# A change to a kernel

A Trainium2 kernel in raw Bass. Each change is traced through the code before it is run; then its result is given, and at the end why.

## The inputs

From the reference program:

~~~python
D_MODEL = 2048
BATCH = 1
SEQ = 256
DEPTH = 1
DEC_BATCH = 8
DEC_SEQ = 1
PAST_LEN = 2048
PAGE_SIZE = 128
NSA_HEADS = 16
NSA_KV_HEADS = 2
NSA_GROUP = NSA_HEADS // NSA_KV_HEADS
NSA_DH = 64
CMP_BLOCK = 32
CMP_STRIDE = 16
CMP_SPAN = CMP_BLOCK // CMP_STRIDE
CMP_HIDDEN = 64
SEL_BLOCK = 64
SEL_TOPK = 16
SEL_FORCE = 1.0e6
NSA_WINDOW = 512
DIL_PAIRS = ((128, 1), (512, 4), (2048, 16))
DIL_GROUPS = len(DIL_PAIRS)
DIL_HPG = 4
DIL_HEADS = DIL_GROUPS * DIL_HPG
DIL_DH = 128
ROPE_THETA = 500000.0
ROPE_FRACTION = 4
RMS_EPS = 1e-6
D_FF = ((8 * D_MODEL + 3 * 256 - 1) // (3 * 256)) * 256
Q_BLOCK = 128
NEG_INF = -1e30
NSA_Q_W = NSA_HEADS * NSA_DH
NSA_KV_W = 3 * 2 * NSA_KV_HEADS * NSA_DH
NSA_GATE_W = 3 * NSA_HEADS
DIL_QKV_W = 3 * DIL_HEADS * DIL_DH
MERGE_W = 2 * D_MODEL
PROJ_W = NSA_Q_W + NSA_KV_W + NSA_GATE_W + DIL_QKV_W + MERGE_W
DIL_OUT_W = DIL_HPG * DIL_DH
kernel_name = 'adaln_nsa_dilated_parallel_decoder_step'
~~~

The reference program's inputs, by name, type and shape:

~~~text
x_prompt: float32 [1, 256, 2048]
x_sample: float32 [8, 1, 2048]
cache_cmp_kv: float32 [1, 160, 128, 2, 2, 64]
cache_sel_kv: float32 [1, 160, 128, 2, 2, 64]
cache_win_kv: float32 [1, 8, 512, 2, 2, 64]
cache_dil1_kv: float32 [1, 8, 128, 2, 4, 128]
cache_dil2_kv: float32 [1, 8, 512, 2, 4, 128]
cache_dil3_kv: float32 [1, 8, 2048, 2, 4, 128]
page_table: int32 [8, 16]
c_prompt: float32 [1, 2048]
c_sample: float32 [8, 2048]
w_ada: float32 [1, 2048, 12288]
b_ada: float32 [1, 12288]
norm1_g: float32 [1, 2048]
w_in: float32 [1, 2048, 10544]
cmp_w1: float32 [1, 2, 32, 64, 64]
cmp_w2: float32 [1, 2, 64, 64]
cmp_pe: float32 [1, 2, 32, 64]
w_br_nsa: float32 [1, 1024, 2048]
w_br_dil: float32 [1, 512, 2048]
w_out: float32 [1, 2048, 2048]
norm2_g: float32 [1, 2048]
w_gate: float32 [1, 2048, 5632]
w_up: float32 [1, 2048, 5632]
w_down: float32 [1, 5632, 2048]
normf_g: float32 [2048]
~~~

## The kernel

This version passes the check below. Parts that the changes do not touch are left out, as marked.

~~~python
from contextlib import ExitStack
import numpy as np
import concourse.bass as bass
import concourse.mybir as mybir
from concourse.alu_op_type import AluOpType as ALU
F32 = mybir.dt.float32
F32R = mybir.dt.float32r
I32 = mybir.dt.int32
U32 = mybir.dt.uint32
ACT = mybir.ActivationFunctionType
AX = mybir.AxisListType
P = 128
D = 2048
KT = D // P
RD = 32
TP, B = 256, 8
T = TP + B
QT = TP // P
PAST, PAGE = 2048, 128
NPG = PAST // PAGE
H, KVH, DH = 16, 2, 64
G = H // KVH
BLK, STRIDE, SELB, TOPK = 32, 16, 64, 16
NBP = TP // STRIDE - 1
# ... lines 25 to 28 left out
NG, HG, DD = 3, 4, 128
DHEADS = NG * HG
# ... lines 31 to 37 left out
CW = 256
SLOT = KT * CW
NEG = -1e30
SC_N, SC_D = DH ** -0.5, DD ** -0.5
EPS = 1e-6
CONST = {}
# ... lines 44 to 50 left out
    CONST[_n] = (_c, _w)
    _c += _w
CONST_W = _c
CONST_P = CONST[S0][0]
CONST_A = CONST["cos_nsa"][0]
# ... lines 56 to 66 left out
        half = rd // 2
# ... lines 68 to 70 left out
        for base in range(0, P, dh):
# ... lines 72 to 81 left out
    add = [np.where(m, 0.0, NEG) for m in ok]
# ... lines 83 to 88 left out
    row = np.arange(P)
# ... lines 90 to 120 left out
        self.sem, self.seen, self.marks, self.n = sem, seen, {}, 0
    def mark(self, *key, by=1):
        self.n += by
        if key:
            assert key not in self.marks, key
            self.marks[key] = self.n
        return self.sem, by
    def at(self, *key):
        if self.seen is None:
            return self.sem, 1
        return self.sem, self.seen[key]
    def last(self):
        return self.sem, self.n
# ... lines 134 to 149 left out
def program(nc, i_, o_, ctx, seen):
    signals = {}
    def sem(name):
        return ctx.enter_context(nc.semaphore(name))
# ... lines 154 to 156 left out
    WORDS = 53192
    mem_at = -(-nc.sbuf_base // 32) * 32
    mem = ctx.enter_context(nc.sbuf_tensor("mem", [P, WORDS], F32))
# ... lines 160 to 165 left out
    def part(words, at=None):
        a = top[0] if at is None else at
        if at is None:
            top[0] += -(-words // 8) * 8
        assert a + words <= WORDS, (a + words, WORDS)
        return mem[:, a:a + words]
    c_all = part(CONST_P)
    def const(name):
        c, w = CONST[name]
        if c < CONST_P:
            return c_all[:, c:c + w]
        return before_c if name == "before" else c_sample[:, c - CONST_P:c - CONST_P + w]
    ident, ones = const("ident"), const("ones")
# ... lines 179 to 185 left out
    rstd0 = top[0]
    rstd = part(T)
    tmp = part(4 * T).rearrange("p (j t) -> p j t", t=T)
    oN0 = top[0]
    oN = part(8 * T).rearrange("p (j t) -> p j t", t=T)
    oD = part(4 * T).rearrange("p (j t) -> p j t", t=T)
# ... lines 192 to 194 left out
    def slot(s, k=KT, n=CW):
        a = ring0 + s * SLOT if s < 3 else fourth
        return piece(a, SLOT, F32)[:, 0:k * n].rearrange("p (k n) -> p k n", n=n)
    qk0 = top[0]
    qK = part(G * T).rearrange("p (j t) -> p j t", t=T)
    kT = part(3 * T).rearrange("p (j t) -> p j t", t=T)
    dqk0 = top[0]
    dqk = part(2 * DHEADS * T).rearrange("p (j t) -> p j t", t=T)
    tmN = part(QT * 6 * P).rearrange("p (q j f) -> p q j f", q=QT, j=6)
    tmV0 = top[0]
    tmV = part(QT * DHEADS * P).rearrange("p (q j f) -> p q j f", q=QT, j=DHEADS)
    tmS = part(30 * P).rearrange("p (j f) -> p j f", f=P)
    gates = part(QT * 48).rearrange("p (q j) -> p q j", q=QT)
# ... lines 208 to 212 left out
    w2 = part(2 * 64).rearrange("p (s e) -> p s e", e=64)
    peT = part(32)
    cmp_all = mem[:, CMP0:top[0]]
    assert top[0] == CMP0 + CMP_W
    peb = part(2)
# ... lines 218 to 226 stand in the diff
    cbsh = mem[:, ctop:ctop + 508]
    chid = mem[:, ctop + 508:ctop + 1016]
# ... lines 229 to 234 stand in the diff
        def take(self, words):
            a = self.a
            self.a += words
            assert self.a <= self.end, (self.a, self.end)
            return a
    def at(a, words):
# ... lines 241 to 247 stand in the diff
    qz = at(z_tmv.take(DHEADS * 64), DHEADS * 64).rearrange("p (j x) -> p j x", x=64)
# ... lines 249 to 268 left out
    S = [at(z_qk.take(SW), SW), at(z_const.take(SW), SW)]
# ... lines 270 to 301 left out
    ADA_PARTS, ADA_K = 6, 2
    ADA_STEPS = KT // ADA_K
    NA = ADA_PARTS * ADA_STEPS
    ADA_FIRST = 3
    NA1 = ADA_FIRST * ADA_STEPS
    def ada_slot(a):
        return a % 3 if a < NA1 else (a - NA1) % 3
    def ada_banks(part_):
        return (bank[3], bank[1]) if part_ < ADA_FIRST else (bank[6], bank[7])
# ... lines 311 to 325 left out
    c_rows = mem[:, region:region + D]
    c_sig = facA.rearrange("p j c -> p (j c)")
    x_tm = mem[:, region + 2 * D:region + 4 * D].rearrange("p (q f) -> p q f", q=QT)
# ... lines 329 to 335 stand in the diff
    def first_page(b):
        return first_pages[0 if b == 0 else 1 + (b - 1) % 2]
    kv_new = mem[:, spare:spare + 2 * B * P]
# ... lines 339 to 341 left out
    runs = ctx.enter_context(nc.sbuf_tensor("runs", [P, B], U32))
    bank = [ctx.enter_context(nc.psum_tensor(f"bank{n}", [P, 512], F32)) for n in range(8)]
    const_loaded = sem("const_loaded")
    pe_, act_, dve_ = signal("pe_step"), signal("act_step"), signal("dve_step")
    outs_stored = signal("outs_stored")
    stage_stored = [signal(f"stage{s}_stored") for s in range(2)]
    cmp_stored, rows_stored = signal("cmp_stored"), signal("rows_stored")
# ... lines 349 to 370 left out
    w_ld = {ph: [sem(f"{ph}_loaded{s}") for s in range(4)] for ph in ("merge", "wout", "ffn", "down")}
    w_ada, w_in, w_out = i_["w_ada"][0], i_["w_in"][0], i_["w_out"][0]
    w_gate, w_up, w_down = i_["w_gate"][0], i_["w_up"][0], i_["w_down"][0]
# ... lines 374 to 379 stand in the diff
        + [(k, h) for k in ("dq", "dk", "dv") for h in range(DHEADS)]
# ... lines 381 to 388 left out
    n1_high = tiles_at((oN0, 12), (at0 + 1024 + 2 * T, 3), (rstd0, 1))
    n1_low = tiles_at((hT0, KT))
    ROPED = ("k", "q", "dq", "dk")
    TURNED = ("k", "v", "dk", "dv")
# ... lines 393 to 413 stand in the diff
        sp.dma_start(c_rows[0:1, :], i_["c_prompt"]).then_inc(c_loaded, 16)
        sp.dma_start(c_rows[1:1 + B, :], i_["c_sample"]).then_inc(c_loaded, 16)
        sp.dma_start(c_all[:, 0:CONST_A], i_["const"][:, 0:CONST_A]).then_inc(const_loaded, 16)
        sp.dma_start(x_tm, i_["x_prompt"][0].rearrange("(q p) f -> p q f", p=P)).then_inc(x_loaded, 16)
        sp.dma_start(x_ts[0:B, :], i_["x_sample"].rearrange("b o f -> (b o) f")).then_inc(x_loaded, 16)
        def ada_load(a):
            part_, step = a // ADA_STEPS, a % ADA_STEPS
# ... lines 421 to 440 left out
        for a in range(NA1, NA1 + 3):
            sp.wait_ge(*pe_.at("acc", NT - 2 if a == NA1 else NT - 1))
            ada_load(a)
# ... lines 444 to 450 stand in the diff
                sp.dma_start(before_c, i_["const"][:, before_at:CONST_W]).then_inc(order_loaded, 16)
        for b in range(B):
            sp.wait_ge(*(dve_.at("am") if b == 0 else pe_.at("s", NU - 1) if b < 3 else pe_.at("win_used", b - 3)))
            sp.dma_start(win[b % 3], i_["cache_win_kv"][0, b].rearrange("(p t) s h d -> p t (s h d)", t=4))\
                .then_inc(*win_in[b % 3].mark("use", b, by=16))
        for w in range(B, USES):
            kv, q = (w - 8) // 4, w % 4
            sp.wait_ge(*pe_.at("used", w - 4))
            for b in (2 * q, 2 * q + 1):
                for g, (_, d) in enumerate(DIL):
                    src = i_[f"cache_dil{g + 1}_kv"][0, b].rearrange("(n r) s h d -> n r s (h d)", r=d)[:, 0, kv]
                    sp.dma_start(dil_rows(kv, b, g), src)\
                        .then_inc(*slot_in[w % 4].mark(*(("use", w) if (b % 2, g) == (1, NG - 1) else ()), by=16))
        def merge_load(s, col):
# ... lines 465 to 471 stand in the diff
            merge_load(s, (C_MERGE, C_MERGE + D, 0)[s])
        with sp.Fori(1, 8) as i:
            cols = [sp.snap(i * CW + C_MERGE), sp.snap(i * CW + (C_MERGE + D))]
# ... lines 475 to 566 left out
    def _(pe):
        mm, turn = nc.tensor.matmul, nc.tensor.transpose
# ... lines 569 to 598 left out
        def ada(a):
            part_, step = a // ADA_STEPS, a % ADA_STEPS
            if step == 0 and part_ not in (0, ADA_FIRST):
                pe.wait_ge(*act_.at("ada_row", part_ - 1))
            pe.wait_ge(*ada_in[ada_slot(a)].at("w", a))
            for k in range(ADA_K):
                for j in range(4):
                    last = mm(ada_banks(part_)[0][32 * j:32 * j + 32, :], siluP[:, step * ADA_K + k, :],
                              slot(ada_slot(a), ADA_K, D)[:, k, j * 512:(j + 1) * 512],
                              start=(step == k == 0), stop=(step == ADA_STEPS - 1 and k == ADA_K - 1))
            last.then_inc(*pe_.mark("ada", a))
        def ada_turn(part_):
            pe.wait_ge(*act_.at("ada_row", part_))
# ... lines 612 to 618 stand in the diff
            if x < NX:
                b, kv, eighth = x // 4, x % 4 // 2, x % 2
# ... lines 621 to 632 left out
            if x >= 2 and x % 2 == 0:
                b, kv = (x - 2) // 4, (x - 2) % 4 // 2
# ... lines 635 to 679 left out
        for n in range(NT + 2):
# ... lines 681 to 688 left out
            if n == 13:
# ... lines 690 to 697 stand in the diff
                m = 48 if n == 0 else P
# ... lines 699 to 725 left out
        def scores(u):
            kind, qt, h = UNITS[u]
            W = P * (qt + 1)
# ... lines 729 to 740 stand in the diff
                    last = mm(z, dqk[:, g * HG + h, qt * P:(qt + 1) * P], dqk[:, DHEADS + g * HG + h, 0:W], start=True, stop=True)
                last.then_inc(*pe_.mark("s", u))
        def probs(u):
# ... lines 744 to 763 stand in the diff
            if u < NU:
# ... lines 765 to 782 stand in the diff
                pe.wait_ge(*dve_.at("mod", ADA_FIRST))
                for b2 in range(2):
                    for c in range(4):
                        mm(bank[7][32 * c:32 * c + 32, 0:NBS], qb[:, 2 * c + b2, :], kcS[:, 2 * c + b2, 0:NBS],
# ... lines 787 to 799 stand in the diff
                    .then_inc(*pe_.mark("spread"))
# ... lines 801 to 950 left out
        heads = ident.rearrange("p (h r) -> p r h", r=RD)
# ... lines 952 to 1055 left out
    def _(act):
        A, cp = nc.scalar.activation, nc.scalar.copy
# ... lines 1058 to 1064 left out
        for k in range(KT + 1):
            if k < KT and k % 2 == 0:
                act.wait_ge(*pe_.at("xT", k))
                cp(xT[:, k, :], bank[2 + k % 4][:, 0:T]).then_inc(*act_.mark("xT", k))
            if k >= 1:
                act.wait_ge(*(act_ if k % 2 else dve_).at("xT", k - 1))
                if k >= 5:
                    act.wait_ge(*dve_.at("sq", k - 5))
# ... lines 1073 to 1081 stand in the diff
        cp(peb[0:64, :], bank[1][0:64, 0:2]).then_inc(*act_.mark("peb"))
        def weights_high(n):
            if n < 2:
                act.wait_ge(*pe_.at("ada", NA1 - 1))
# ... lines 1086 to 1088 left out
            cp(chunk_piece(chunk_high(n), n, F32R), chunk_piece(chunk_low(n), n, F32)).then_inc(*act_.mark("w_high", n))
# ... lines 1090 to 1131 left out
        tiles = dict(enumerate(TILES))
# ... lines 1133 to 1186 left out
        for n in range(NT + 2):
            if n < NT:
# ... lines 1189 to 1202 left out
                cp(tmp[0:m, n % 3, :], bank[n % 4][0:m, 0:T]).then_inc(*act_.mark("raw", n))
            if n == 1:
                act.wait_ge(*pe_.at("gateT"))
                A(gates.rearrange("p q j -> p (q j)"), bank[6][:, 0:96], ACT.Sigmoid).then_inc(*act_.mark())
                A(gates8[0:B, :], bank[6][0:B, 128:176], ACT.Sigmoid).then_inc(*act_.mark("gateS"))
            if n == 10:
                act.wait_ge(*pe_.at("hid", "p"))
                cp(pbsh[0:64, :, 0:NBP], bank[6][64:128, 0:64].rearrange("p (j n) -> p j n", j=4)[:, :, 1:NBP + 1])\
# ... lines 1211 to 1217 stand in the diff
            if n >= 2:
                tm(n - 2)
        used = {}
        for n in range(NT):
            if TILES[n][0] in TURNED:
                act_.marks["tm_bank", n] = act_.marks[used.get(n % 2, ("gateS",))]
                used[n % 2] = ("tm", n)
        def pt_copy(u):
# ... lines 1226 to 1251 stand in the diff
            if u < NU:
                kind, qt, h = UNITS[u]
                W = P * (qt + 1)
# ... lines 1255 to 1265 stand in the diff
            if 1 <= u <= NU:
# ... lines 1267 to 1277 stand in the diff
            y = 5 * b + i
# ... lines 1279 to 1281 left out
            cp(key_buffer(y), bank[4 + y % 2][:, :]).then_inc(*act_.mark("ky", y))
        def exponentials(c):
            act.wait_ge(*dve_.at("snm", c))
            A(S[c % 2][:, 0:520], S[c % 2][:, 0:520], ACT.Exp, bias=stat_n[:, 0:1], scale=SC_N,
              accum_out=stat_d[:, c, 0:1]).then_inc(*act_.mark())
            A(S[c % 2][:, 520:656], S[c % 2][:, 520:656], ACT.Exp, bias=stat_n[:, 1:2], scale=SC_N,
              accum_out=stat_d[:, c, 1:2]).then_inc(*act_.mark("se", c))
# ... lines 1289 to 1310 left out
        for z in range(0, NG * B, 2):
# ... lines 1312 to 1317 left out
            if z == 12:
                act.wait_ge(*dve_.at("stats"))
                A(st_e[0:8, :], st_e[0:8, :], ACT.Exp, scale=SC_N).then_inc(*act_.mark("weights"))
            dil_copy(z)
        act.wait_ge(*dve_.at("dm"))
        A(Ed[:, 0:384], bank[0][:, 0:384], ACT.Exp, bias=dstat[:, 4:5], scale=SC_D, accum_out=dstat[:, 5:6]).then_inc(*act_.mark())
# ... lines 1324 to 1333 stand in the diff
        cp(oRd[0][:, 0:4, :].rearrange("p b f -> p (b f)"), bank[1][:, :]).then_inc(*act_.mark())
        act.wait_ge(*pe_.at("pvN"))
        cp(oRd[1], bank[3][:, 3 * P:4 * P]).then_inc(*act_.mark("oRd"))
        act.wait_ge(*pe_.at("oTd"))
        cp(oD[:, :, TP:T], bank[4][:, 0:RD].rearrange("p (b h) -> p h b", b=B)).then_inc(*act_.mark("oD"))
        def high(a, buffer, f, k_tiles, done):
            raw = piece(a, SLOT, F32)[:, 0:k_tiles * CW].rearrange("p (k n) -> p k n", n=CW)[:, :, f * P:(f + 1) * P]
            cp(half_chunk(buffer, k_tiles), raw).then_inc(done, 1)
        def sigmoids(i, s, first):
            for f in range(2):
                act.wait_ge(mg_half, i * 6 + (2 * s + f + 1))
                if not first and s == f == 0:
                    act.wait_ge(mg_t, i * 4)
# ... lines 1347 to 1353 stand in the diff
                        act.wait_ge(mg_half, i * 6 + (n - 2))
                    high(slot_at(s), merge_high[n % 3], f, 12 if s == 2 else KT, mg_high)
                    if first and n in (0, 2):
                        for k in range(KT) if n == 0 else range(KT, KT + 12):
# ... lines 1358 to 1364 stand in the diff
                    sigmoids(i, 1, first)
        xs = [hT[:, k, :] for k in range(KT)] + [oN[:, k, :] for k in range(8)] + [oD[:, k, :] for k in range(4)]
        sig = tmp
        act.wait_ge(*act_.at("oD"))
# ... lines 1369 to 1443 left out
    def _(dve):
        v = nc.vector
        def link(ins):
            ins.then_inc(*dve_.mark())
            dve.wait_ge(*dve_.last())
# ... lines 1449 to 1475 left out
        def ada_mod(part_):
            j16 = slice(part_ * KT, (part_ + 1) * KT)
            dve.wait_ge(*pe_.at("ada_turn", part_))
            v.tensor_tensor(modT[:, j16, :].rearrange("p (j f) c -> p j f c", f=4),
                            ada_banks(part_)[1][:, :].rearrange("p (f j c) -> p j f c", f=4, j=4)[:, :, :, 0:9],
                            biasT[:, j16].rearrange("p (j f) -> p j f", f=4).unsqueeze(3).broadcast_to([P, 4, 4, 9]), ALU.add)\
                .then_inc(*dve_.mark("mod", part_))
# ... lines 1483 to 1533 left out
        def norm(tag, g, shift):
# ... lines 1535 to 1540 left out
            if shift is not None:
                scale = modT[:, (shift + 1) * KT:(shift + 2) * KT, :]
# ... lines 1543 to 1558 left out
        for n in range(NT):
            kind, j = TILES[n]
# ... lines 1561 to 1566 stand in the diff
                        .then_inc(*dve_.mark(*(("vpairs",) if (h, l) == (1, 1) else ())))
            if n == 11:
                dve.wait_ge(*act_.at("bsh", "p"))
                for s in range(2):
                    both = slice(2 * s, 2 * s + 2)
                    v.scalar_tensor_tensor(out=phid[0:64, both, 0:NBP], in0=bank[6][0:64, 0:64].rearrange("p (j n) -> p j n", j=4)[:, both, 0:NBP],
                                           scalar=peb[0:64, s:s + 1], in1=pbsh[0:64, both, 0:NBP],
# ... lines 1574 to 1580 stand in the diff
                link(v.tensor_tensor(g48, bank[7][:, 0:48].rearrange("p (j h) -> p j h", j=3),
                                     const("head_of").unsqueeze(1).broadcast_to([P, 3, H]), ALU.mult))
                link(v.tensor_reduce(gatesS, g48, AX.X, ALU.add))
# ... lines 1584 to 1592 left out
            if kind == "q":
                kv = j // 4
# ... lines 1595 to 1617 left out
        def select(u):
# ... lines 1619 to 1621 left out
            if u == 9:
# ... lines 1623 to 1630 left out
                v.tensor_copy(knew, kT[:, 1:3, TP:T]).then_inc(*dve_.mark())
                dve.wait_ge(*dve_.last())
                for kv in range(2):
                    r = slice(kv * DH, (kv + 1) * DH)
                    for b2 in range(2):
# ... lines 1636 to 1646 stand in the diff
                link(v.tensor_reduce(stat_n[:, 0:1], bank[7][:, 0:NBS], AX.X, ALU.max))
# ... lines 1648 to 1659 stand in the diff
                dve_.marks["cpg",] = dve_.n
                link(v.tensor_reduce(sc, imp[0:H, :].rearrange("p (j r) -> p j r", r=4), AX.X, ALU.add))
                link(v.tensor_tensor(ranks[0:H, 0, 1:NSEL], ranks[0:H, 0, 1:NSEL],
# ... lines 1663 to 1689 stand in the diff
                    dve.wait_ge(*stage_stored[z].at("last"))
            if u >= 2:
                dve.wait_ge(*pe_.at("pt", u - 2))
# ... lines 1693 to 1719 stand in the diff
                                       mx[:, 0:1]).then_inc(*dve_.mark())
                v.tensor_tensor_reduce(e[:, 2 * W:3 * W], bank[1][:, 0:W], mask[:, 2 * W:3 * W], 1.0, -3e38, ALU.add, ALU.max,
                                       mx[:, 1:2]).then_inc(*dve_.mark("max", u))
                dve.wait_ge(*dve_.last())
                link(v.tensor_tensor(mx[:, 0:1], mx[:, 0:1], mx[:, 1:2], ALU.max))
                v.tensor_scalar(nm[:, 0:1], mx[:, 0:1], -SC_D, None, ALU.mult).then_inc(*dve_.mark("nm", u))
                whole(WHOLE[u:u + 1])
# ... lines 1727 to 1734 stand in the diff
            s_ = S[c % 2]
# ... lines 1736 to 1739 left out
            mask = am[:, c, :].unsqueeze(1).unsqueeze(3).broadcast_to([P, 4, 32, 4])
# ... lines 1741 to 1763 left out
            v.tensor_copy(PTs[c % 2][0:B, 5 * P:7 * P], bank[3][0:B, P:3 * P]).then_inc(*dve_.mark("pt", "s", c))
# ... lines 1765 to 1820 left out
        def merge(i, first=False):
# ... lines 1822 to 1876 left out
                    v.tensor_tensor(rstd, rstd, tmp[:, 0, :], ALU.add).then_inc(*dve_.mark(*(("sum", "n2") if j == KT - 1 else ())))
# ... lines 1878 to 1937 left out
        def down(i, u, before, kept_before=True, very_first=False):
# ... lines 1939 to 1964 left out
def kernel(**inputs):
# ... lines 1966 to 1968 left out
    for _ in range(2):
        nc = bacc.Bacc("TRN2", target_bir_lowering=False, num_devices=1)
        ins = {n: nc.dram_tensor("in_" + n, s, I32 if n == "page_table" else F32, kind="ExternalInput").ap()
               for n, s in INS.items() if n not in PACKED}
        ins["const"] = nc.dram_tensor("in_const", (P, CONST_W), F32, kind="ExternalInput").ap()
        ins["cmp_all"] = nc.dram_tensor("in_cmp_all", (P, CMP_W), F32, kind="ExternalInput").ap()
        ins["pages"] = nc.dram_tensor("in_pages", (P, B), I32, kind="ExternalInput").ap()
# ... lines 1976 to 1984 left out
~~~

## The check

Each version is built for the chip and then run in the instruction-level simulator with its race detector on. The run must end, and the outputs must be finite and agree with the reference within bounds. A version can fail by a data race, a semaphore race, a deadlock, NaN or inf, wrong values, a read of memory that it has not written, or a refusal by the build. The simulator fills memory that was never written with NaN and refuses most reads of bytes that still belong to an earlier tile.

## Change 1, to the kernel above

~~~diff
--- before.py
+++ after.py
@@ -218,9 +218,9 @@
     kcP, vcP = part(16), part(P)
     small = part(96)
     at0 = top[0]
-    PB = 9 * P - 3 * P + 16
-    E = part(2 * PB).rearrange("p (u k) -> p u k", u=2)
-    PT = part(PB)
+    EW = 8 * P
+    E = part(2 * EW).rearrange("p (u k) -> p u k", u=2)
+    PT = [part(4 * P), tmp.rearrange("p j t -> p (j t)")[:, 4 * P:8 * P]]
     rt = mem[:, at0 + 1024:at0 + 1024 + 2 * T].rearrange("p (j t) -> p j t", t=T)
     stage = mem[:, at0:at0 + 1024].rearrange("p (u q f) -> p u q f", u=2, q=QT)
     ctop = at0
@@ -229,6 +229,11 @@
     cgl = mem[:, ctop + 1016:ctop + 1524]
     kTcP = mem[:, tmV0:tmV0 + 512].rearrange("p (j n) -> p j n", j=4)
     pbsh, phid, pgl = (mem[:, tmV0 + 512 + 64 * n:tmV0 + 576 + 64 * n].rearrange("p (j n) -> p j n", j=4) for n in range(3))
+    pgv = mem[:, tmV0 + 704:tmV0 + 704 + 4 * NBP]
+    cmp_p = tmN[:, :, 0:2, :].rearrange("p q j f -> p q (j f)")[:, :, 0:H * NBP].rearrange("p q (x n) -> p q x n", n=NBP)
+    cmp_stat = small[:, 40:72].rearrange("p (q x) -> p q x", q=QT)
+    cos_at = CONST["cos_nsa"][0]
+    cmp_pt = mem[:, cos_at:cos_at + 8 * P].rearrange("p (q f) -> p q f", q=QT)
     class Zone:
         def __init__(self, a, words):
             self.a, self.end = a, a + words
@@ -241,7 +246,7 @@
         return mem[:, a:a + words]
     z_qk, z_dqk = Zone(qk0, (G + 3) * T), Zone(dqk0, 2 * DHEADS * T)
     z_tmn, z_tmv = Zone(dqk0 + 2 * DHEADS * T, QT * 6 * P), Zone(tmV0, QT * DHEADS * P)
-    z_tmp, z_const, z_at = Zone(rstd0 + T, 4 * T), Zone(CONST_A, CONST["rowsel"][0] - CONST_A), Zone(at0, 2 * PB + PB)
+    z_tmp, z_const, z_at = Zone(rstd0 + T, 4 * T), Zone(CONST_A, CONST["rowsel"][0] - CONST_A), Zone(at0, 2 * EW + 4 * P)
     slot3 = z_dqk.take(4096)
     c_sample = at(z_tmv.take(CONST["before"][0] - CONST_P), CONST["before"][0] - CONST_P)
     qb = at(z_tmv.take(B * 32), B * 32).rearrange("p (b r) -> p b r", r=32)
@@ -329,7 +334,7 @@
     x_ts = mem[:, region + 4 * D:region + 5 * D]
     vec_rows = mem[:, region + 5 * D:region + 5 * D + 2 * P].rearrange("p (u f) -> p u f", u=2)
     assert region + 5 * D + 512 <= fourth
-    ada_row = tmp.rearrange("p j t -> p (j t)")[:, 0:1024].rearrange("p (u n) -> p u n", u=2)
+    ada_row = tmp.rearrange("p j t -> p (j t)")[:, 0:512]
     y_tm, y_ts = x_tm, x_ts
     KS0 = mem[:, fourth:fourth + 4096]
     first_pages = [mem[:, a:a + 4096] for a in (hT0, region, region + 4096)]
@@ -374,6 +379,8 @@
     w_bn, w_bd = i_["w_br_nsa"][0], i_["w_br_dil"][0]
     def rows(w, c, n=CW):
         return w[:, c].rearrange("(k p) n -> p k n", p=P)
+    def head_rows(kv, c):
+        return w_bn[kv * G * DH:(kv + 1) * G * DH, c].rearrange("(k d) n -> d k n", d=DH)
     CHUNKS = [(C_GATE, 48)] + [(C_KV + P * j, P) for j in range(6)] + [(P * j, P) for j in range(8)] \
         + [(C_DIL + P * j, P) for j in range(3 * DHEADS)]
     TILES = [("gate", 0)] + [(("k", "v")[j % 2], j // 2) for j in range(6)] + [("q", j) for j in range(8)] \
@@ -393,21 +400,21 @@
     def made(n):
         return dve_.at("roped", n) if TILES[n][0] in ROPED else act_.at("raw", n)
     LASTN = NT - 1
-    UNITS = [("d", qt, h) for h in range(HG) for qt in range(QT)] + [("n", qt, h) for h in range(H) for qt in range(QT)]
+    UNITS = [("d", qt, h) for h in range(HG) for qt in range(QT)] + [("n", qt, g) for g in range(G) for qt in range(QT)]
     ND = HG * QT
     NU = len(UNITS)
     NF = NA - NA1
-    STEP_AT = {1 + i * (NU - 2) // NF: NA1 + i for i in range(NF)}
-    PART_END = {1 + (ADA_STEPS * (i + 1) - 1) * (NU - 2) // NF: ADA_FIRST + i for i in range(NF // ADA_STEPS)}
+    UNIT_OF_STEP = {NA1 + i: i if i < 2 else i - 1 for i in range(NF)}
+    PART_END = {UNIT_OF_STEP[(p + 1) * ADA_STEPS - 1]: p for p in range(ADA_FIRST, ADA_PARTS)}
+    TURN_AT = {10: ADA_FIRST, 21: ADA_FIRST + 1, NU + 1: ADA_FIRST + 2}
+    assert max(UNIT_OF_STEP.values()) == NU - 2 and NF == 3 * ADA_STEPS
     def blocks(u):
         kind, qt, h = UNITS[u]
         W = P * (qt + 1)
         if kind == "n":
-            kv = h // G
-            out = [(br * W + kb * P, P, tmN[:, kb, 2 * (br + 1) + 1, kv * DH:(kv + 1) * DH])
-                   for br in range(2) for kb in range(qt + 1)]
-            return out + [(2 * W, NBP, vcP[0:NBP, kv * DH:(kv + 1) * DH])]
-        return [(g * W + kb * P, P, tmV[:, kb, g * HG + h, :]) for g in range(NG) for kb in range(qt + 1)]
+            return [((2 * kv + br) * W + kb * P, tmN[:, kb, 2 * (br + 1) + 1, kv * DH:(kv + 1) * DH])
+                    for kv in range(KVH) for br in range(2) for kb in range(qt + 1)]
+        return [(g * W + kb * P, tmV[:, kb, g * HG + h, :]) for g in range(NG) for kb in range(qt + 1)]
     block = ctx.enter_context(nc.Block())
     @block.sync
     def _(sp):
@@ -444,7 +451,7 @@
         for a in range(NA1 + 3, NA):
             sp.wait_ge(*pe_.at("ada", a - 3))
             ada_load(a)
-            if a == NA1 + 8:
+            if a == NA1 + 12:
                 sp.wait_ge(*dve_.at("sample_q"))
                 before_at = CONST["before"][0]
                 sp.dma_start(c_sample, i_["const"][:, CONST_P:before_at]).then_inc(sample_const, 16)
@@ -465,7 +472,8 @@
             if s < 2:
                 sp.dma_start(slot(s), rows(w_in, bass.ds(col, CW))).then_inc(w_ld["merge"][s], 16)
             else:
-                sp.dma_start(slot(2)[:, 0:8, :], rows(w_bn, slice(0, CW))).then_inc(w_ld["merge"][2], 16)
+                for kv in range(KVH):
+                    sp.dma_start(slot(2)[kv * DH:(kv + 1) * DH, 0:8, :], head_rows(kv, slice(0, CW))).then_inc(w_ld["merge"][2], 16)
                 sp.dma_start(slot(2)[:, 8:12, :], rows(w_bd, slice(0, CW))).then_inc(w_ld["merge"][2], 16)
         for s in range(3):
             sp.wait_ge(*pe_.at("used", 13 + s))
@@ -612,7 +620,7 @@
             if part_ not in (0, ADA_FIRST):
                 pe.wait_ge(*dve_.at("mod", part_ - 1))
             for f in range(4):
-                last = turn(ada_banks(part_)[1][:, f * P:(f + 1) * P], ada_row[:, part_ % 2, f * P:(f + 1) * P], ident)
+                last = turn(ada_banks(part_)[1][:, f * P:(f + 1) * P], ada_row[:, f * P:(f + 1) * P], ident)
             last.then_inc(*pe_.mark("ada_turn", part_))
         NX = 4 * B
         def sample_compress(x):
@@ -690,8 +698,10 @@
                 pe.wait_ge(*act_.at("gelu", "p"))
                 for h in range(2):
                     mm(bank[7][h * DH:(h + 1) * DH, 0:NBP], w2[0:64, 0, :], pgl[0:64, h, 0:NBP], start=True, stop=True)
-                for h in range(2):
-                    last = mm(bank[6][0:NBP, P + h * DH:P + (h + 1) * DH], pgl[0:64, 2 + h, 0:NBP], w2[0:64, 1, :], start=True, stop=True)
+                for base in (0, DH):
+                    for h in range(2):
+                        last = mm(bank[6][base:base + 2 * NBP, P + h * DH:P + (h + 1) * DH], pgv[0:64, 2 * NBP * h:2 * NBP * (h + 1)],
+                                  w2[0:64, 1, :], start=True, stop=True)
                 last.then_inc(*pe_.mark("kvc", "p"))
             if n < NT:
                 kind = TILES[n][0]
@@ -729,12 +739,11 @@
             if u >= 1:
                 pe.wait_ge(*dve_.at("max", u - 1))
             if kind == "n":
-                kv, g = h // G, h % G
-                r = slice(kv * DH, (kv + 1) * DH)
-                q = qK[r, g, qt * P:(qt + 1) * P]
                 for br in range(2):
-                    mm(bank[0][:, br * W:(br + 1) * W], q, kT[r, br + 1, 0:W], start=True, stop=True)
-                mm(bank[1][:, 0:NBP], q, kcP[r, 0:NBP], start=True, stop=True).then_inc(*pe_.mark("s", u))
+                    for kv in range(KVH):
+                        r = slice(kv * DH, (kv + 1) * DH)
+                        last = mm(bank[kv][:, br * W:(br + 1) * W], qK[r, h, qt * P:(qt + 1) * P], kT[r, br + 1, 0:W], start=True, stop=True)
+                last.then_inc(*pe_.mark("s", u))
             else:
                 for g in range(NG):
                     z = bank[0][:, g * W:(g + 1) * W] if g < 2 else bank[1][:, 0:W]
@@ -744,20 +753,42 @@
             pe.wait_ge(*dve_.at("p", u))
             if u >= 1:
                 pe.wait_ge(*act_.at("pt", u - 1))
-            for n, (c, k, _) in enumerate(blocks(u)):
-                last = turn(bank[2 + n // 4][0:k, (n % 4) * P:(n % 4 + 1) * P], E[:, u % 2, c:c + k], ident)
+            for n, (c, _) in enumerate(blocks(u)):
+                last = turn(bank[2 + n // 4][:, (n % 4) * P:(n % 4 + 1) * P], E[:, u % 2, c:c + P], ident)
             last.then_inc(*pe_.mark("pt", u))
         def pv(u):
             kind, qt, h = UNITS[u]
             pe.wait_ge(*act_.at("pt", u))
             if u >= 2:
                 pe.wait_ge(*act_.at("o", u - 2))
-            z = bank[4 + u % 2]
-            out = z[(h % 2) * DH:(h % 2 + 1) * DH, 0:P] if kind == "n" else z[:, 0:P]
+            out = bank[4 + u % 2][:, 0:P]
             bl = blocks(u)
-            for n, (c, k, v) in enumerate(bl):
-                last = mm(out, v, PT[0:k, n * P:(n + 1) * P], start=(n == 0), stop=(n == len(bl) - 1))
+            if kind == "n":
+                r = slice(h % 2 * DH, h % 2 * DH + 2 * NBP)
+                mm(out, vcP[r, :], cmp_pt[r, qt, h // 2 * P:(h // 2 + 1) * P], start=True, stop=False)
+                half = len(bl) // 2
+                for n in range(half):
+                    for kv in range(KVH):
+                        t = kv * half + n
+                        last = mm(out[kv * DH:(kv + 1) * DH, :], bl[t][1], PT[t // 4][:, t % 4 * P:(t % 4 + 1) * P],
+                                  start=False, stop=(n == half - 1))
+            else:
+                for n, (_, v) in enumerate(bl):
+                    last = mm(out, v, PT[n // 4][:, n % 4 * P:(n % 4 + 1) * P], start=(n == 0), stop=(n == len(bl) - 1))
             last.then_inc(*pe_.mark("pv", u))
+        def cmp_scores():
+            for qt in range(QT):
+                for g in range(G):
+                    for kv in range(KVH):
+                        r, x = slice(kv * DH, (kv + 1) * DH), (qt * G + g) * KVH + kv
+                        last = mm(bank[7][:, x * NBP:(x + 1) * NBP], qK[r, g, qt * P:(qt + 1) * P], kcP[r, 0:NBP], start=True, stop=True)
+            last.then_inc(*pe_.mark("cmp_s"))
+        def cmp_turns(qt):
+            pe.wait_ge(*(act_.at("cmp_pt", 0) if qt else dve_.at("cmp_p")))
+            for g in range(G):
+                last = mm(bank[7][g % 2 * DH:g % 2 * DH + 2 * NBP, g // 2 * P:(g // 2 + 1) * P],
+                          cmp_p[:, qt, 2 * g:2 * g + 2, :].rearrange("p x n -> p (x n)"), ident, start=True, stop=True)
+            last.then_inc(*pe_.mark("cmp_t", qt))
         pe.wait_ge(*act_.at("kvc", "p"))
         pe.wait_ge(*dve_.at("kvc", "p"))
         for u in range(NU + 2):
@@ -765,18 +796,24 @@
                 scores(u)
             if u == 0:
                 pe.wait_ge(*act_.at("tm", LASTN))
-            if u in STEP_AT:
-                ada(STEP_AT[u])
+                cmp_scores()
+            for a, at_unit in UNIT_OF_STEP.items():
+                if at_unit == u:
+                    ada(a)
+            if u in (3, 4):
+                cmp_turns(u - 3)
+            if u == ND:
+                pe.wait_ge(*act_.at("cmp_pt", 1))
             if 1 <= u <= NU:
                 probs(u - 1)
             if u >= 2:
                 pv(u - 2)
-            if u - 2 in PART_END:
-                if PART_END[u - 2] == ADA_FIRST + 1:
+            if u in TURN_AT:
+                if TURN_AT[u] == ADA_FIRST + 1:
                     pe.wait_ge(*dve_.at("am"))
                     pe.wait_ge(*act_.at("cpt"))
-                ada_turn(PART_END[u - 2])
-            if u == 18:
+                ada_turn(TURN_AT[u])
+            if u == 14:
                 pe.wait_ge(sample_const, 16)
                 pe.wait_ge(kv_loaded, 32)
                 pe.wait_ge(*dve_.at("sample_q"))
@@ -787,13 +824,13 @@
                            start=(b2 == 0), stop=(b2 == 1))
                 pe.wait_ge(*dve_.at("gx"))
                 mm(bank[7][:, P:P + 192], const("rowsel2")[0:B, :], gx[0:B, :], start=True, stop=True).then_inc(*pe_.mark("cs"))
-            if u == 20:
+            if u == 16:
                 pe.wait_ge(*dve_.at("cp"))
                 mm(bank[7][0:H, 0:NBS], const("group"), pcmp[:, 0:NBS], start=True, stop=True).then_inc(*pe_.mark("imp"))
-            if u == 21:
+            if u == 17:
                 pe.wait_ge(*dve_.at("cpg"))
                 turn(bank[7][0:NBS, P:2 * P], pcmp[:, 0:NBS], ident).then_inc(*pe_.mark("cpt"))
-            if u == 23:
+            if u == 19:
                 pe.wait_ge(*dve_.at("sel"))
                 pe.wait_ge(*act_.at("cpt"))
                 mm(bank[7][:, 2 * P:3 * P], const("spread")[0:H, :], selx[0:H].rearrange("p c j -> p (c j)"), start=True, stop=True)\
@@ -1073,9 +1110,9 @@
                 A(tmp[:, (k - 1) % 4, :], xT[:, k - 1, :], ACT.Square).then_inc(*act_.mark("sq", k - 1))
         def ada_out(part_):
             act.wait_ge(*pe_.at("ada", (part_ + 1) * ADA_STEPS - 1))
-            if part_ >= 2:
-                act.wait_ge(*pe_.at("ada_turn", part_ - 2))
-            cp(ada_row[:, part_ % 2, :], ada_banks(part_)[0][:, :]).then_inc(*act_.mark("ada_row", part_))
+            if part_ >= 1:
+                act.wait_ge(*pe_.at("ada_turn", part_ - 1))
+            cp(ada_row, ada_banks(part_)[0][:, :]).then_inc(*act_.mark("ada_row", part_))
         act.wait_ge(*dve_.at("ms", "n1"))
         A(rstd, rstd, ACT.Sqrt).then_inc(*act_.mark("root", "n1"))
         act.wait_ge(*pe_.at("pe"))
@@ -1211,7 +1248,10 @@
                     .then_inc(*act_.mark("bsh", "p"))
             if n == 11:
                 act.wait_ge(*dve_.at("hid", "p"))
-                A(pgl[0:64, :, 0:NBP], phid[0:64, :, 0:NBP], ACT.Gelu_apprx_tanh).then_inc(*act_.mark("gelu", "p"))
+                A(pgl[0:64, 0:2, 0:NBP], phid[0:64, 0:2, 0:NBP], ACT.Gelu_apprx_tanh).then_inc(*act_.mark())
+                for h in range(2):
+                    A(pgv[0:64, 3 * NBP * h:3 * NBP * h + NBP], phid[0:64, 2 + h, 0:NBP], ACT.Gelu_apprx_tanh)\
+                        .then_inc(*act_.mark(*(("gelu", "p") if h else ())))
             if n == 13:
                 act.wait_ge(*pe_.at("kvc", "p"))
                 cp(kcP[:, 0:NBP], bank[7][:, 0:NBP]).then_inc(*act_.mark("kvc", "p"))
@@ -1226,26 +1266,15 @@
             act.wait_ge(*pe_.at("pt", u))
             if u >= 1:
                 act.wait_ge(*pe_.at("pv", u - 1))
-            bl = blocks(u)
-            full = sum(k == P for _, k, _ in bl)
-            marks = []
-            for c in range(0, full, 4):
-                w = min(4, full - c) * P
-                marks.append((PT[:, c * P:c * P + w], bank[2 + c // 4][:, 0:w]))
-            if full < len(bl):
-                n = len(bl) - 1
-                marks.append((PT[0:NBP, n * P:(n + 1) * P], bank[2 + n // 4][0:NBP, (n % 4) * P:(n % 4 + 1) * P]))
-            for n, (o, s) in enumerate(marks):
-                cp(o, s).then_inc(*act_.mark(*(("pt", u) if n == len(marks) - 1 else ())))
+            tiles_ = len(blocks(u))
+            for c in range(0, tiles_, 4):
+                w = min(4, tiles_ - c) * P
+                cp(PT[c // 4][:, 0:w], bank[2 + c // 4][:, 0:w]).then_inc(*act_.mark(*(("pt", u) if c + 4 >= tiles_ else ())))
         def o_copy(u):
             kind, qt, h = UNITS[u]
             act.wait_ge(*pe_.at("pv", u))
             z = bank[4 + u % 2]
-            if kind == "n":
-                r = slice((h % 2) * DH, (h % 2 + 1) * DH)
-                cp(oN[r, h // 2, qt * P:(qt + 1) * P], z[r, 0:P]).then_inc(*act_.mark("o", u))
-            else:
-                cp(oD[:, h, qt * P:(qt + 1) * P], z[:, 0:P]).then_inc(*act_.mark("o", u))
+            cp((oN if kind == "n" else oD)[:, h, qt * P:(qt + 1) * P], z[:, 0:P]).then_inc(*act_.mark("o", u))
         for u in range(NU + 2):
             if u - 1 in PART_END:
                 ada_out(PART_END[u - 1])
@@ -1255,11 +1284,11 @@
                 act.wait_ge(*dve_.at("nm", u))
                 e = E[:, u % 2, :]
                 if kind == "n":
-                    for br in range(3):
-                        a, z = (br * W, (br + 1) * W) if br < 2 else (2 * W, 2 * W + NBP)
-                        A(e[:, a:z], e[:, a:z], ACT.Exp, bias=small[:, 8 * (u % 2) + br:8 * (u % 2) + br + 1], scale=SC_N,
-                          accum_out=small[:, 16 + 8 * (u % 2) + br:17 + 8 * (u % 2) + br])\
-                            .then_inc(*act_.mark(*(("e", u) if br == 2 else ())))
+                    for x in range(2 * KVH):
+                        a, z = x * W, (x + 1) * W
+                        A(e[:, a:z], e[:, a:z], ACT.Exp, bias=small[:, 8 * (u % 2) + x:8 * (u % 2) + x + 1], scale=SC_N,
+                          accum_out=small[:, 16 + 8 * (u % 2) + x:17 + 8 * (u % 2) + x])\
+                            .then_inc(*act_.mark(*(("e", u) if x == 2 * KVH - 1 else ())))
                 else:
                     A(e[:, 0:3 * W], e[:, 0:3 * W], ACT.Exp, bias=small[:, 8 * (u % 2):8 * (u % 2) + 1], scale=SC_D,
                       accum_out=small[:, 16 + 8 * (u % 2):17 + 8 * (u % 2)]).then_inc(*act_.mark("e", u))
@@ -1267,11 +1296,19 @@
                 pt_copy(u - 1)
             if u >= 2:
                 o_copy(u - 2)
-            if u == 19:
+            if u == 1:
+                act.wait_ge(*dve_.at("cmp_m"))
+                A(cmp_p, cmp_p, ACT.Exp, scale=SC_N).then_inc(*act_.mark("cmp_e"))
+            if u in (3, 4):
+                act.wait_ge(*pe_.at("cmp_t", u - 3))
+                for base in (0, DH):
+                    r = slice(base, base + 2 * NBP)
+                    cp(cmp_pt[r, u - 3, :], bank[7][r, :]).then_inc(*act_.mark(*(("cmp_pt", u - 3) if base else ())))
+            if u == 15:
                 act.wait_ge(*dve_.at("cm"))
                 A(pcmp[:, 0:NBS], bank[7][:, 0:NBS], ACT.Exp, bias=stat_n[:, 1:2], scale=SC_N,
                   accum_out=dstat[:, 0:1]).then_inc(*act_.mark("ce"))
-            if u == 21:
+            if u == 17:
                 act.wait_ge(*pe_.at("cpt"))
                 cp(ptc[0:NBS, :], bank[7][0:NBS, P:2 * P]).then_inc(*act_.mark("cpt"))
         def keys_copy(b, i):
@@ -1324,10 +1361,9 @@
         A(Ed[:, 384:408], Ed[:, 384:408], ACT.Exp, bias=dstat[:, 4:5], scale=SC_D, accum_out=dstat[:, 6:7]).then_inc(*act_.mark("de"))
         act.wait_ge(*pe_.at("oT"))
         for kv in range(2):
-            for odd in range(2):
-                cp(oN[odd * DH:(odd + 1) * DH, kv * 4:kv * 4 + 4, TP:T],
-                   bank[7][kv * DH:(kv + 1) * DH, 0:P].rearrange("p (b h) -> p h b", b=B)[:, kv * G + odd:(kv + 1) * G:2, :])\
-                    .then_inc(*act_.mark(*(("oN",) if (kv, odd) == (1, 1) else ())))
+            r = slice(kv * DH, (kv + 1) * DH)
+            cp(oN[r, :, TP:T], bank[7][r, 0:P].rearrange("p (b h) -> p h b", b=B)[:, kv * G:(kv + 1) * G, :])\
+                .then_inc(*act_.mark(*(("oN",) if kv else ())))
         act.wait_ge(*pe_.at("dpt", 0))
         cp(PTd[:, 0:3 * P], bank[6][:, 0:3 * P]).then_inc(*act_.mark("PTd"))
         act.wait_ge(*pe_.at("pvD", 0))
@@ -1347,7 +1383,7 @@
                 A(sig[:, 2 * s + f, :], bank[4 * f + s][:, 0:T], ACT.Sigmoid).then_inc(mg_sig, 1)
         def merge(i, first):
             for s in range(3):
-                act.wait_ge(w_ld["merge"][s], i * (32 if s == 2 else 16) + (32 if s == 2 else 16))
+                act.wait_ge(w_ld["merge"][s], i * (48 if s == 2 else 16) + (48 if s == 2 else 16))
                 for f in range(2):
                     n = 2 * s + f
                     if not first or n >= 3:
@@ -1358,7 +1394,8 @@
                             cp(half_tile(x_high[k]), xs[k]).then_inc(*act_.mark("x_high", k))
                 if s == 0 and not first:
                     act.wait_ge(mg_half, i * 6)
-                    act.dma_start(slot(2)[:, 0:8, :], rows(w_bn, bass.ds(i * CW, CW))).then_inc(w_ld["merge"][2], 16)
+                    for kv in range(KVH):
+                        act.dma_start(slot(2)[kv * DH:(kv + 1) * DH, 0:8, :], head_rows(kv, bass.ds(i * CW, CW))).then_inc(w_ld["merge"][2], 16)
                     act.dma_start(slot(2)[:, 8:12, :], rows(w_bd, bass.ds(i * CW, CW))).then_inc(w_ld["merge"][2], 16)
                 if s == 2:
                     sigmoids(i, 0, first)
@@ -1561,6 +1598,7 @@
             if n + 2 < NT:
                 weights_low(n + 2)
             if n == 2:
+                v.memset(pgv, 0.0).then_inc(*dve_.mark())
                 dve.wait_ge(*act_.at("raw", 2))
                 for h, l in PARTS:
                     v.tensor_copy(kTcP[l * DH:(l + 1) * DH, 2 + h, :], tmp[h * DH:(h + 1) * DH, 2, 0:TP].rearrange("p (m l) -> p l m", l=2)[:, l, :])\
@@ -1574,7 +1612,9 @@
                                            op0=ALU.add, op1=ALU.add).then_inc(*dve_.mark(*(("hid", "p") if s else ())))
             if n == 13:
                 dve.wait_ge(*pe_.at("kvc", "p"))
-                v.tensor_copy(vcP[0:NBP, :], bank[6][0:NBP, P:2 * P]).then_inc(*dve_.mark("kvc", "p"))
+                for base in (0, DH):
+                    r = slice(base, base + 2 * NBP)
+                    v.tensor_copy(vcP[r, :], bank[6][r, P:2 * P]).then_inc(*dve_.mark(*(("kvc", "p") if base else ())))
             if n == 1:
                 dve.wait_ge(*pe_.at("gateS"))
                 g48 = rt[:, 0, 0:48].rearrange("p (j h) -> p j h", j=3)
@@ -1636,11 +1676,11 @@
                         v.tensor_copy(qb[r, b2:B:2, 16 * b2 + G * kv:16 * b2 + G * kv + G],
                                       qK[r, :, TP + b2:T:2].rearrange("p g b -> p b g")).then_inc(*dve_.mark())
                 v.tensor_copy(qz[:, :, 0:64:9], dqnew).then_inc(*dve_.mark("sample_q"))
-            if u == 16:
+            if u == 13:
                 dve.wait_ge(sample_const, 16)
                 v.tensor_tensor(gx[0:B].rearrange("p (c g) -> p c g", c=4), gates8[0:B].unsqueeze(1).broadcast_to([B, 4, 48]),
                                 const("pairof")[0:B].unsqueeze(2).broadcast_to([B, 4, 48]), ALU.mult).then_inc(*dve_.mark("gx"))
-            if u == 18:
+            if u == 14:
                 dve.wait_ge(*pe_.at("cs"))
                 v.tensor_tensor(gx.rearrange("p (c h) -> p c h", h=H), bank[7][:, P:P + 192].rearrange("p (c h) -> p c h", h=H),
                                 const("head_of").unsqueeze(1).broadcast_to([P, 12, H]), ALU.mult).then_inc(*dve_.mark())
@@ -1648,12 +1688,12 @@
                 v.tensor_scalar(stat_n[:, 1:2], stat_n[:, 0:1], -SC_N, None, ALU.mult).then_inc(*dve_.mark("cm"))
                 v.tensor_reduce(gate12.rearrange("p c r -> p (c r)"), gx.rearrange("p (c h) -> p c h", h=H), AX.X, ALU.add)\
                     .then_inc(*dve_.mark())
-            if u == 19:
+            if u == 15:
                 dve.wait_ge(*act_.at("ce"))
                 link(v.tensor_scalar(dstat[:, 0:1], dstat[:, 0:1], 1e-30, None, ALU.max))
                 link(v.reciprocal(dstat[:, 0:1], dstat[:, 0:1]))
                 v.tensor_scalar(pcmp[:, 0:NBS], pcmp[:, 0:NBS], dstat[:, 0:1], None, ALU.mult).then_inc(*dve_.mark("cp"))
-            if u == 20:
+            if u == 16:
                 dve.wait_ge(*pe_.at("imp"))
                 v.tensor_copy(imp[0:H, 0:NBS], bank[7][0:H, 0:NBS]).then_inc(*dve_.mark())
                 link(v.tensor_scalar(pcmp[:, 0:NBS], pcmp[:, 0:NBS], gatesS[:, 0:1], None, ALU.mult))
@@ -1663,27 +1703,50 @@
                                      imp[0:H, :].rearrange("p (j r) -> p j r", r=4)[:, 0:NSEL - 1, 3], ALU.add))
                 link(v.tensor_tensor(sc, sc, const("keep")[0:H], ALU.mult))
                 link(v.tensor_tensor(sc, sc, const("force")[0:H], ALU.add))
-            if u == 21:
+            if u == 17:
                 dve.wait_ge(order_loaded, 16)
                 link(v.tensor_tensor(rk[0:H], other, mine, ALU.is_equal))
                 link(v.tensor_tensor(rk[0:H], rk[0:H], const("before")[0:H].rearrange("p (j i) -> p j i", i=NSEL), ALU.mult))
                 link(v.tensor_reduce(rank, rk[0:H], AX.X, ALU.add))
-            if u == 22:
+            if u == 18:
                 link(v.tensor_tensor(rk[0:H], other, mine, ALU.is_gt))
                 link(v.tensor_reduce(count, rk[0:H], AX.X, ALU.add))
                 link(v.tensor_tensor(rank, rank, count, ALU.add))
                 link(v.tensor_scalar(rank, rank, float(TOPK), None, ALU.is_lt))
                 v.tensor_tensor(selx[0:H], ranks[0:H, 1, 0:32].unsqueeze(1).broadcast_to([H, 4, 32]),
                                 const("selmask")[0:H].unsqueeze(2).broadcast_to([H, 4, 32]), ALU.mult).then_inc(*dve_.mark("sel"))
-            if u == 23:
+            if u == 19:
                 dve.wait_ge(*pe_.at("spread"))
                 v.tensor_scalar(am, bank[7][:, 2 * P:3 * P].rearrange("p (c j) -> p c j", c=4), -1.0, -NEG, ALU.add, ALU.mult)\
                     .then_inc(*dve_.mark("am"))
+        def compressed(u):
+            def over_tokens(name):
+                return const(name).rearrange("p (q n) -> p q n", q=QT).unsqueeze(2).broadcast_to([P, QT, H, NBP])
+            def over_blocks(a):
+                return a.unsqueeze(3).broadcast_to([P, QT, H, NBP])
+            if u == 0:
+                dve.wait_ge(*cmp_stored.at("p_cmp"))
+                dve.wait_ge(*pe_.at("cmp_s"))
+                link(v.tensor_tensor(cmp_p, bank[7][:, 0:QT * H * NBP].rearrange("p (q x n) -> p q x n", q=QT, n=NBP),
+                                     over_tokens("cmp_add"), ALU.add))
+                link(v.tensor_reduce(cmp_stat, cmp_p, AX.X, ALU.max))
+                v.tensor_tensor(cmp_p, cmp_p, over_blocks(cmp_stat), ALU.subtract).then_inc(*dve_.mark("cmp_m"))
+            if u == 2:
+                dve.wait_ge(*act_.at("cmp_e"))
+                link(v.tensor_tensor(cmp_p, cmp_p, over_tokens("cmp_mul"), ALU.mult))
+                link(v.tensor_reduce(cmp_stat, cmp_p, AX.X, ALU.add))
+                link(v.tensor_scalar(cmp_stat, cmp_stat, 1e-30, None, ALU.max))
+                link(v.reciprocal(cmp_stat, cmp_stat))
+                for kv in range(KVH):
+                    v.tensor_tensor(cmp_stat[:, :, kv:H:KVH], cmp_stat[:, :, kv:H:KVH], gates[:, :, kv * G:(kv + 1) * G], ALU.mult)\
+                        .then_inc(*dve_.mark())
+                dve.wait_ge(*dve_.last())
+                v.tensor_tensor(cmp_p, cmp_p, over_blocks(cmp_stat), ALU.mult).then_inc(*dve_.mark("cmp_p"))
         for u in range(NU):
             kind, qt, h = UNITS[u]
             W = P * (qt + 1)
             c = 8 * (u % 2)
-            mx, nm, den = small[:, 32:35], small[:, c:c + 3], small[:, 16 + c:19 + c]
+            mx, nm, den = small[:, 32:36], small[:, c:c + 4], small[:, 16 + c:20 + c]
             e = E[:, u % 2, :]
             if u == 0:
                 for z in range(2):
@@ -1693,27 +1756,20 @@
             dve.wait_ge(*pe_.at("s", u))
             if kind == "n":
                 mask = const("causal")[:, 0:P] if qt == 0 else const("causal")[:, P:3 * P]
-                for br in range(2):
-                    v.tensor_tensor_reduce(e[:, br * W:(br + 1) * W], bank[0][:, br * W:(br + 1) * W], mask, 1.0, -3e38,
-                                           ALU.add, ALU.max, mx[:, br:br + 1]).then_inc(*dve_.mark())
-                v.tensor_tensor_reduce(e[:, 2 * W:2 * W + NBP], bank[1][:, 0:NBP], const("cmp_add")[:, qt * NBP:(qt + 1) * NBP],
-                                       1.0, -3e38, ALU.add, ALU.max, mx[:, 2:3]).then_inc(*dve_.mark("max", u))
+                for x in range(2 * KVH):
+                    v.tensor_tensor_reduce(e[:, x * W:(x + 1) * W], bank[x // 2][:, x % 2 * W:(x % 2 + 1) * W], mask, 1.0, -3e38,
+                                           ALU.add, ALU.max, mx[:, x:x + 1]).then_inc(*dve_.mark(*(("max", u) if x == 2 * KVH - 1 else ())))
                 dve.wait_ge(*dve_.last())
                 v.tensor_scalar(nm, mx, -SC_N, None, ALU.mult).then_inc(*dve_.mark("nm", u))
                 whole(WHOLE[u:u + 1])
                 dve.wait_ge(*act_.at("e", u))
-                link(v.tensor_tensor_reduce(e[:, 2 * W:2 * W + NBP], e[:, 2 * W:2 * W + NBP],
-                                            const("cmp_mul")[:, qt * NBP:(qt + 1) * NBP], 1.0, 0.0, ALU.mult, ALU.add,
-                                            den[:, 2:3]))
                 link(v.tensor_scalar(den, den, 1e-30, None, ALU.max))
                 link(v.reciprocal(den, den))
-                g3 = gates[:, qt, :].rearrange("p (r h) -> p r h", h=H)[:, :, h]
-                v.tensor_tensor(den[:, 0:2], den[:, 0:2], g3[:, 1:3], ALU.mult).then_inc(*dve_.mark())
-                link(v.tensor_tensor(den[:, 2:3], den[:, 2:3], g3[:, 0:1], ALU.mult))
-                for br in range(3):
-                    a, z = (br * W, (br + 1) * W) if br < 2 else (2 * W, 2 * W + NBP)
-                    v.tensor_scalar(e[:, a:z], e[:, a:z], den[:, br:br + 1], None, ALU.mult)\
-                        .then_inc(*dve_.mark(*(("p", u) if br == 2 else ())))
+                g4 = gates[:, qt, :].rearrange("p (r kv g) -> p kv r g", r=3, kv=KVH)[:, :, 1:3, h]
+                link(v.tensor_tensor(den.rearrange("p (kv r) -> p kv r", kv=KVH), den.rearrange("p (kv r) -> p kv r", kv=KVH), g4, ALU.mult))
+                for x in range(2 * KVH):
+                    v.tensor_scalar(e[:, x * W:(x + 1) * W], e[:, x * W:(x + 1) * W], den[:, x:x + 1], None, ALU.mult)\
+                        .then_inc(*dve_.mark(*(("p", u) if x == 2 * KVH - 1 else ())))
             else:
                 mask = const("dilmask")[:, 0:3 * P] if qt == 0 else const("dilmask")[:, 3 * P:9 * P]
                 v.tensor_tensor_reduce(e[:, 0:2 * W], bank[0][:, 0:2 * W], mask[:, 0:2 * W], 1.0, -3e38, ALU.add, ALU.max,
@@ -1727,8 +1783,10 @@
                 dve.wait_ge(*act_.at("e", u))
                 link(v.reciprocal(den[:, 0:1], den[:, 0:1]))
                 v.tensor_scalar(e[:, 0:3 * W], e[:, 0:3 * W], den[:, 0:1], None, ALU.mult).then_inc(*dve_.mark("p", u))
-            if u - 3 in PART_END:
-                ada_mod(PART_END[u - 3])
+            if u - 1 in TURN_AT:
+                ada_mod(TURN_AT[u - 1])
+            if u < ND:
+                compressed(u)
             select(u)
         ada_mod(ADA_PARTS - 1)
         def softmax(c):
~~~

### Trace

1. Hunks in order.
 - E grows to 2×1024 words; PT becomes 512 words plus `tmp` words 512 to 1023.
 - New views: `pgv` (tmV0+704), `cmp_p` (tmN, j 0:2), `cmp_stat` (small 40:72), `cmp_pt` (1024 words at cos_nsa). z_at is resized and `ada_row` becomes one 512-word buffer.
 - `head_rows`; UNITS drops from 40 to 24; new ada schedule; `blocks` covers both kv heads; the c_sample load moves to a = NA1+12.
 - Merge weights use three DMAs (48).
 - PE: vcP block matmuls, scores into banks 0/1, pv, `cmp_scores`/`cmp_turns` in bank 7, sample steps at 14, 16, 17, 19.
 - ACT: ada_out wait, gelu into pgv, pt_copy, o_copy, four exps, cmp_e, cmp_pt, oN copy, merge waits.
 - DVE: pgv memset, two vcP copies, shifted selects, `compressed`, four-part softmax, ada_mod timing.

2. Schedule. ND = 8, NU = 24, NF = 24. Step 24 runs at unit 0, steps 25 and 26 at 1, step 47 at 22, so the assert holds. PART_END = {6:3, 14:4, 22:5}; ACT runs ada_out at 7, 15, 23. PE turns at 10, 21, 25; DVE takes mod 3 at 11, mod 4 at 22, and mod 5 after its loop.

3. Does `ada` deadlock? Part 4 starts with a=32 at unit 7 and waits for ada_row 3. ACT produces it at the head of unit 7, needing step 31 from PE unit 6. Part 5 starts with a=40 at unit 15, where ACT's ada_out(4) needs step 39 (unit 14) and turn 3 (unit 10). ada_out(5) at 23 needs turn 4 (unit 21), and turn 5 at 25 needs mod 4 (DVE 22). These close. For parts 1 and 2, `ada_out` now waits on turn part_-1, and ada part 2 waits on ada_row 1, so turn 0 must be issued before ada part 2. Those calls are left out.

4. The SP load gate: a=36 is loaded first (unit 11), then SP waits for sample_q, made by DVE at unit 9. Step 37 is needed at unit 12. No cycle.

5. Sample chain: gx at DVE 13, cs at PE 14, cm at DVE 14, ce at ACT 15, cp at DVE 15, imp at PE 16, cpg at DVE 16, cpt at PE/ACT 17, sel at DVE 18, spread at PE 19, am at DVE 19. Each wait looks to the same or an earlier unit, after that unit's p has been made. PE 14 waits for mod 3 (DVE 11), so bank 7 is free of turn 3; turn 4 at 21 waits for am and cpt. Closed.

6. Compressed chain: PE unit 0 writes cmp_s after waiting on `tm` LASTN; DVE 0 makes cmp_m; ACT 1 makes cmp_e; DVE 2 makes cmp_p; PE 3 turns qt 0; ACT 3 copies it; PE 4 waits on `cmp_pt` 0 before reusing bank 7; ACT 4 copies; PE 8 waits on cmp_pt 1, before turn 3 and before pv(8) at unit 10. No cycle in these lines. The store behind `cmp_stored.at("p_cmp")` is left out.

7. Shapes. cmp_s column x·15 with x ≤ 31 ends at 480 ≤ 512. cmp_p needs 240 words per q of 256. cmp_turns gives [30,128] at partition 0 or 64, four column blocks, which is the full bank; ACT copies rows 0:30 and 64:94 only, the rows written. pv reads `vcP[r, :]` and `cmp_pt[r, qt, h // 2 * P:...]` with the same r.

8. Is vcP right? pgv holds head 0 at 0:15 and head 1 at 45:60, the rest memset to zero at DVE n=2. The h=0 slice 0:30 gives head 0 rows and 15 zero rows; h=1 slice 30:60 gives zeros, then head 1. So vcP is block diagonal, rows (kv, n), matching cmp_p's x = 2g+kv. ACT's gelu waits on "hid", a DVE mark later than the memset. Both 30-row copies are written before the `kvc` mark. Closed.

9. Accumulation in pv: one `start=True` matmul over all 128 partitions clears and sets the bits, then both halves add with start=False. Per the Trainium skill's PSUM page, bits are per quadrant and column, so every quadrant is set and nothing is lost. t = kv·half+n picks the block and PT tile alike; for qt=1, t runs 0 to 7 over PT[0] and PT[1].

10. Softmax: x = 2kv+br; bank[x // 2] columns x%2·W, up to 512. g4 gives [P,2,2] in order kv, r=1:3, matching den. Cols 0:4, 8:12, 16:20, 24:28, 32:36 and 40:72 of small are disjoint. Each DVE op has one PSUM input. A fully masked compressed row gives exp(0)=1, times 0, sum clamped to 1e-30, hence 0, finite.

11. PT[1] against ada_row: words 512:1024 and 0:512 are disjoint. tmp's last raw tile is transposed before `tm` LASTN, which PE waits for at unit 0 before any probs. The old ada_row held the same 1024 words across the units. cmp_pt overwrites the tables at cos_nsa after the roping; its first write follows cmp_p on DVE, itself after every rope. The width of the tables that follow, and what z_const holds, are left out.

12. Row tiles: in `scores`, kv 0 and 1 write separate banks. In `cmp_scores` they alternate row groups 0:64 and 64:128 into bank 7, all quadrants, 15 columns each. The PSUM page says different row tiles may not write one bank at once, and that at four or more columns this raises an error on silicon. Nothing but PE's queue separates them. This is a genuine chip hazard; whether the simulator's detector models two writes from one engine is not settled by the code. The columns are disjoint and each matmul is self-contained, so the values are not at risk in an ordered model.

13. Merge: head_rows puts head kv·8+k on partitions kv·64 to kv·64+63, slot k, as o_copy and the TP:T copy now store oN. Three DMAs total 48; ACT waits 48(i+1), the complete total, and reloads after mg_half. Any other waiter on that semaphore is left out.

14. Space: E plus PT[0] is 2560 words against 2352, up 208; the total is left out. `whole(WHOLE[u:u+1])` now runs only 24 times; WHOLE's length is left out.

15. Weighing: dataflow, layouts and printed waits agree throughout. The riskiest new access is `cmp_scores` into bank 7 from two row groups, ordered only by PE's queue; its reader is closed by `dve.wait_ge(*pe_.at("cmp_s"))`. If it is flagged, the failure would be a bank conflict. The unseen WHOLE and space sums come next. A pass is forecast.

Verdict before the run: it passes the check (chance of passing: 68 in 100).

### Result

The version failed with a data race.

~~~text
PsumBankConflict: PSUM bank conflict (core 0): PE WRITE(bank7) and the earlier PE WRITE(bank7) both use PSUM bank 7, partitions 0-31, and nothing orders them: the earlier instruction is PE instruction #3466 and engine PE is only synchronized with PE instructions through #3462. PSUM collision: two Tensor Engine matmuls from different row tiles (stationary operands at SBUF partitions 0 and 64, tiling mode 64x128) write the same PSUM bank quadrant (partitions 0-127 and 0-127) without ordering. The PE array runs different row tiles of one tiling mode concurrently; on trn2 this is NRT error 1004 (PSUM_COLLISION) at 4 or more fp32 columns per matmul and silently wrong sums at 1-2 columns.
Prior Instruction I-4660 :  PE Matmult wait:S[act_step]>=391 out=[dt.float32@bank7_set:[[512, 128], [1, 15]]] in=[dt.float32@mem_set+49752:[[53192, 64], [1, 15]], dt.float32@mem_set+29696:[[53192, 64], [1, 128]]] start_tensor_calc=True stop_tensor_calc=True tile_size=(64, 128) tile_position=(0, 0) 
Current Instruction I-4661 :  PE Matmult out=[dt.float32@bank7_set+15:[[512, 128], [1, 15]]] in=[dt.float32@mem_set+3454040:[[53192, 64], [1, 15]], dt.float32@mem_set+3433984:[[53192, 64], [1, 128]]] start_tensor_calc=True stop_tensor_calc=True tile_size=(64, 128) tile_position=(64, 0) 
~~~

## Trying a fix

Step 12 found this hazard. I-4660 and I-4661 are the kv 0 and kv 1 matmuls of `cmp_scores`: stationary partitions 0 and 64, columns 0 and 15 of bank 7. One wait between the row tiles, with `kv` outermost, supplies the missing order without another bank.

~~~diff
--- before.py
+++ after.py
@@ -778,10 +778,12 @@
             last.then_inc(*pe_.mark("pv", u))
         def cmp_scores():
-            for qt in range(QT):
-                for g in range(G):
-                    for kv in range(KVH):
+            for kv in range(KVH):
+                if kv:
+                    pe.wait_ge(*pe_.last())
+                for qt in range(QT):
+                    for g in range(G):
                         r, x = slice(kv * DH, (kv + 1) * DH), (qt * G + g) * KVH + kv
                         last = mm(bank[7][:, x * NBP:(x + 1) * NBP], qK[r, g, qt * P:(qt + 1) * P], kcP[r, 0:NBP], start=True, stop=True)
-            last.then_inc(*pe_.mark("cmp_s"))
+                last.then_inc(*pe_.mark(*(("cmp_s",) if kv else ())))
         def cmp_turns(qt):
             pe.wait_ge(*(act_.at("cmp_pt", 0) if qt else dve_.at("cmp_p")))
~~~

All sixteen kv 0 matmuls finish before the first kv 1 matmul, and `cmp_s` still marks the last write. Columns keep their places. The extra count is marked on PE before its wait, so no deadlock follows. In `scores` the row tiles use separate banks, and `pv` is ordered by `o`. The main risk is a second fault in unseen aliases around `cmp_pt` or in later units. Chance of passing: 70 in 100.

The patched version passed the check.

The patched version passed, which confirms that order between the two row tiles was the missing piece; it was not run on a chip. The patch cures the fault: one wait stands at the only change of row tile in `cmp_scores`. It gives up any overlap of the kv 0 and kv 1 products. Giving each kv a bank of its own, as `scores` does, would be another mend if a second bank is free at that point, with DVE's read split to match.

## Why change 1 failed

The deciding rule is in the message and in the Trainium skill's PSUM page: different row tiles of one tiling mode may run at once and must not write the same bank and quadrant together, and disjoint columns do not help. Before the change, the compressed scores were made inside `scores(u)`, where a single `r` served all of a unit's writes, and the next unit waited on `dve_.at("max", u - 1)`. A run on a chip would likely raise the collision error, since each matmul here writes 15 columns and the page reports the error from 4 columns up.

The trace in hindsight. Step 12 described the fault exactly: the matmuls "alternate row groups 0:64 and 64:128 into bank 7, all quadrants, 15 columns each". It then left open whether the detector covers two writes from one engine, and step 15 ranked the finding under a pass. The check lists data races, so a hazard the PSUM page calls an error should have decided the forecast.

Step 12's remark that "the values are not at risk in an ordered model" was no ground for a pass: the page says that different row tiles may not access one bank at the same time, and leaves it to software to keep them apart. Step 15 was right that the `cmp_s` wait closes the reader, but that wait only orders DVE's read after the last matmul and puts nothing between the writers, so its claim that "printed waits agree throughout" was false.

The sums left open in step 14 did not stop the patched version.

To carry over. When a change brings together matmuls whose operands start at different SBUF partitions, list the row tile, bank and quadrants of each pair that no wait separates. Two row tiles of one tiling mode writing one bank and quadrant need to be kept apart, for example by separate banks, a real wait or an explicit drain; disjoint columns and PE queue order are not enough.
